# A change to a kernel

A Trainium2 kernel in raw Bass. Each change is traced through the code before it is run; then its result is given, and at the end why.

## The inputs

From the reference program:

~~~python
D_MODEL = 1024
BATCH = 1
SEQ = 256
DEPTH = 2
CHUNK = 64
N_META = 16
D_MIX = D_MODEL
D_POOL = D_MIX // 4
D_CONV = D_MIX // 4
D_RET = D_MIX - D_POOL - D_CONV
POOL_WINDOWS = (2, 4, 8, 16)
N_POOL_GROUPS = len(POOL_WINDOWS)
POOL_GROUP = D_POOL // N_POOL_GROUPS
CONV_WIDTH = 31
RET_HEADS = 4
RET_HEAD_DIM = D_RET // RET_HEADS
ROPE_BASE = 10000.0
D_FF = ((8 * D_MODEL // 3 + 63) // 64) * 64
D_IN = D_POOL + 2 * D_CONV + 4 * D_RET
DEEPNORM_ALPHA = (2.0 * DEPTH) ** 0.25
DEEPNORM_BETA = (8.0 * DEPTH) ** -0.25
LN_EPS = 1e-5
HEAD_DIM = 64
Q_BLOCK = 128
EPS = 1e-6
NEG_INF = -1e30
A_HEADS = 8
A_PATTERNS = ((128, 1), (512, 4), (2048, 16))
B_HEADS = 4
B_DK = 64
B_DV = 128
B_GATE_RANK = 16
B_GATE_TAU = 16.0
B_CHUNK = 64
C_HEADS = 8
C_KV_HEADS = 2
C_WINDOW = 128
D_HEADS = 8
D_Q_RANK = 384
D_KV_RANK = 256
D_NOPE = 64
D_ROPE = 32
D_V = 64
D_FF_2 = -(-8 * D_MODEL // (3 * 256)) * 256
L0_IN = sum(L0_IN_SIZES)
L0_MIX = A_HEADS * HEAD_DIM + B_HEADS * B_DV
def setup_inputs(seed=0):
    out = dict(first_inputs(seed))
    for name, value in second_inputs(seed + 1).items():
        if name != "x":
            out[name + "_2"] = value
    return out
def setup_inputs(seed=0):
    import zlib
    import numpy as np
    out = dict(_drawn_inputs(seed))
    spreads = {}
    factors = {'conv_db': 3.476,
     'conv_ln_b': 6.91,
     'norm_ffn_post_2': 3.329,
     'gla_norm_2': 3.473,
     'mla_q_norm_2': 8.0,
     'mla_kv_norm_2': 7.509}
    for name, (base, spread) in spreads.items():
        noise = np.random.default_rng([zlib.crc32(name.encode()), seed]).standard_normal(out[name].shape)
        drawn = base * np.exp(spread * noise) if base else spread * noise
        out[name] = __import__('jax').numpy.asarray(drawn.astype(out[name].dtype))
    for name, factor in factors.items():
        out[name] = (out[name] * factor).astype(out[name].dtype)
    return out
~~~

## The kernel

This version passes the check below. Parts that the changes do not touch are left out, as marked.

~~~python
from contextlib import ExitStack
import numpy as np
import concourse.bass as bass
from concourse import mybir
F32 = mybir.dt.float32
F32R = mybir.dt.float32r
I32 = mybir.dt.int32
ALU = mybir.AluOpType
ACT = mybir.ActivationFunctionType
AX = mybir.AxisListType
P = 128
D = 1024
KD = D // P
META = 16
SEQ = 256
T = META + SEQ
LAYERS = 2
FT = 22
# ... lines 19 to 25 left out
UP_BLOCKS = 2 * KD
DOWN_BLOCKS = FT
SLOT = DOWN_BLOCKS * P
FFN_CHUNKS = FT + KD
IN_GROUPS = [2] * 10 + [1] * 2
OUT_CHUNKS = KD // 2
# ... lines 32 to 45 left out
class Seen:
    def __init__(self):
        self.n = {}
    def at(self, sem, ahead):
        return self.n.get(sem.name, 0) + ahead
    def skip(self, sem, by):
        self.n[sem.name] = self.n.get(sem.name, 0) + by
    def next(self, sem, by=1):
        self.skip(sem, by)
        return self.at(sem, 0)
class Stream:
# ... lines 57 to 59 left out
    def value(self, ahead, pairs=0, plus=0):
        return pairs * 2 + (self.c + ahead + plus)
    def loads(self, ahead, pairs=0):
        return pairs * 16 + ((self.c + ahead) // 2 + 1) * 16
    def slot(self, ahead):
        return (self.c + ahead) % 2
    def wslot(self, ahead):
        return (self.c + ahead + self.flip) % 2
# ... lines 68 to 78 left out
def pairs_of(eng, n, step, done=2):
    for c in range(done):
        step(c // 2, c % 2, False)
    with eng.Fori(done // 2, n // 2 - 1) as i:
# ... lines 83 to 86 left out
def forward(nc, a):
    with ExitStack() as ctx:
        cursor = [-(-nc.sbuf_base // 32) * 32]
        limit = nc.sbuf_usable_end
        T4 = T * 4
        S = SEQ
        def place(name, shape, dt=F32, offset=None):
            if offset is None:
                offset = cursor[0]
                cursor[0] += -(-int(np.prod(shape[1:])) * 4 // 32) * 32
                assert cursor[0] <= limit, (name, cursor[0], limit)
            return nc.alloc_sbuf_tensor_at(name, list(shape), dt, offset=offset)
        def placer(take):
            return lambda name, shape, dt=F32: place(name, shape, dt, take(int(np.prod(shape[1:])) * 4))
        raw = place("raw", [P, 2, SLOT])
        w_hi = place("w_hi", [P, 2, SLOT], F32R)
        w_lo = place("w_lo", [P, 2, SLOT], F32R)
        h = place("h", [P, KD, T])
        h_hi = place("h_hi", [P, KD * T], F32R)
        h_lo = place("h_lo", [P, KD * T], F32R)
        y_at = cursor[0]
        y = place("y", [P, KD, T])
        sq_at = cursor[0]
        sq = place("sq", [P, KD, T])
        ghi_at = cursor[0]
        g_hi = place("g_hi", [P, FT, T], F32R)
# ... lines 113 to 118 stand in the diff
        uvec = place("uvec", [P, NU])
        sinks = place("sinks", [P, 8])
        eps = place("eps", [P, 3])
        wgb = place("wgb", [P, 2 * DEFER, 2])
        xstat = place("xstat", [P, 3, 20])
        std = place("std", [P, T])
        rstd = place("rstd", [P, T])
        acc = place("acc", [P, T])
        sig_at = cursor[0]
        sig = place("sig", [P, 2, T])
        gf = place("gf", [P, 2, T])
        decay_at = cursor[0]
        decay = place("decay", [P, 3, HEADS, T])
# ... lines 132 to 135 left out
        rest_at = cursor[0]
        spans = ((ghi_at + KD * T4, glo_at), (glo_at + KD * T4, g_end), (rest_at, limit))
# ... lines 138 to 146 left out
        one = placer(region((ghi_at + KD * T4, glo_at), (glo_at + KD * T4, g_end), (late_end, limit)))
# ... lines 148 to 159 left out
        q_ffn = place("q_ffn", [P, 2, 2, T], offset=ghi_at + 16 * T4)
        q_in = place("q_in", [P, 2, 2, T], offset=sig_at)
        smalls = placer(region((sq_at, sq_at + KD * T4)))
# ... lines 163 to 170 left out
        o_std = place("o_std", [P, 2, T], offset=sq_at + 6 * T4)
        x_tok = place("x_tok", [P, 3, D], offset=ghi_at)
# ... lines 173 to 192 left out
        both = placer(both_at)
# ... lines 194 to 236 left out
        ps = [ctx.enter_context(nc.psum_tensor(f"bank{i}", [P, 512], F32)) for i in range(8)]
        def sem(name):
            return ctx.enter_context(nc.semaphore(name))
# ... lines 240 to 259 left out
        y_ready = sem("y_ready")
# ... lines 261 to 367 left out
        gla_std = sem("gla_std")
        gla_done = sem("gla_done")
        c_sqd = sem("c_sqd")
        c_var = sem("c_var")
        c_std = sem("c_std")
        c_nrm = sem("c_nrm")
        c_hi = sem("c_hi")
        c_ready = sem("c_ready")
        qd_ready = sem("qd_ready")
        qd_copied = sem("qd_copied")
        qd_roped = sem("qd_roped")
        kn_ready = sem("kn_ready")
        kn_copied = sem("kn_copied")
        vd_ready = sem("vd_ready")
        vd_copied = sem("vd_copied")
        kd_ready = sem("kd_ready")
        out_t = sem("out_t")
        out_c = sem("out_c")
        stored = sem("stored")
        dve_seq = sem("dve_seq")
        act_seq = sem("act_seq")
        block = ctx.enter_context(nc.Block())
        def hs(buf, k, lo=0, n=T):
            return buf[:, k * T + lo:k * T + lo + n]
        def us(buf, k, lo=0, n=T):
            return buf[:, k * U + lo:k * U + lo + n]
        def ucol(buf, col):
            return buf[:].rearrange("p (k u) -> p k u", u=U)[:, :, col]
        def half(buf, hd, lo, n):
            return buf[64 * (hd % 2):64 * (hd % 2) + 64, hd // 2, lo:lo + n]
        def both_tiles(row, lo=0):
            return row[:, lo:T].rearrange("p (a n) -> p a n", a=1).broadcast_to([P, 2, T - lo])
# ... lines 400 to 417 left out
        def _(sp):
# ... lines 419 to 424 left out
            def load(src, blocks, ahead, pairs=0):
                slot = st.slot(ahead)
                sp.wait_ge(w_ready, st.value(ahead, pairs, 1))
                sp.dma_start(raw[:, slot, 0:blocks * P], src).then_inc(loaded[slot], 16)
            def ffn(i):
                for name, n, blocks in (("up_w", FT, UP_BLOCKS), ("down_w", KD, DOWN_BLOCKS)):
                    src = a[name].rearrange("f c p n -> (f c) p n")
                    ahead = 0
                    if i == 0 and name == "up_w":
# ... lines 434 to 437 left out
                        ahead = 1
                    with sp.Fori(ahead, n // 2) as c:
                        for j in range(2):
                            load(src[bass.ds(c * 2 + i * n + j, 1)].rearrange("a p n -> (a p) n"), blocks, j, c)
                    st.c += n
            def straight(chunks):
                for i, (src, blocks) in enumerate(chunks):
                    load(src, blocks, i)
                st.c += len(chunks)
            for l in range(LAYERS):
                ffn(l * 2)
                straight([(a["in_w"][l, c, :, 0:n * KD * P], n * KD) for c, n in enumerate(IN_GROUPS)])
                straight([(a["out_w"][l, c], 2 * KD) for c in range(OUT_CHUNKS)])
                ffn(l * 2 + 1)
            straight([(a["even_w"][c, :, 0:n * KD * P], n * KD) for c, n in enumerate(EVEN_GROUPS)])
            straight([(a["out_w"][2, c], 2 * KD) for c in range(OUT_CHUNKS)])
            ffn(4)
            straight([(a["odd_w"][c, :, 0:n * KD * P], n * KD) for c, n in enumerate(ODD_GROUPS)])
            straight([(a["ukv_w"], 16)] + [(a["uq_w"][c], 12) for c in range(2)])
            straight([(a["out_w"][3, c], 2 * KD) for c in range(OUT_CHUNKS)])
# ... lines 458 to 465 left out
        def _(pool):
# ... lines 467 to 473 left out
            def add_tiles(ready, source, n, tiles=KD - 1):
                for m in range(1, tiles):
# ... lines 476 to 478 left out
                    pool.tensor_tensor(acc[:, 0:n], acc[:, 0:n] if m > 1 else source[:, 0, 0:n], source[:, m, 0:n],
                                       ALU.add).then_inc(acc_added if m < tiles - 1 else acc_ready, 1)
                seen.skip(ready, KD)
            def residual_sums(taken):
# ... lines 483 to 487 left out
                for k in range(1, KD):
                    pool.wait_ge(y_ready, seen.at(y_ready, k + 1))
                    if k > 1:
                        pool.wait_ge(acc_added, seen.next(acc_added))
                    pool.tensor_tensor(acc[:, lo:], acc[:, lo:] if k > 1 else y[:, 0, lo:], y[:, k, lo:], ALU.add)\
# ... lines 493 to 496 left out
                    pool.tensor_tensor(acc2[:, lo:], acc2[:, lo:] if k > 1 else sqb[:, 0, lo:], sqb[:, k % 2, lo:],
                                       ALU.add)\
                        .then_inc(acc2_added if k < KD - 1 else acc2_ready, 1)
                seen.skip(y_ready, KD)
# ... lines 501 to 533 left out
                add_tiles(squared, sq, S)
                add_tiles(squared, sq, S, KD)
                add_tiles(squared, sq, S)
        @block.tensor
        def _(pe):
            seen, st, first = Seen(), Stream(), First()
            def mm3(out, w, x, first, last):
                pe.matmul(out, w[0], x[0], start=first, stop=False)
                pe.matmul(out, w[0], x[1], start=False, stop=False)
                return pe.matmul(out, w[1], x[0], start=False, stop=last)
            def wpair(slot, b, n=1):
                return w_hi[:, slot, b * P:(b + n) * P], w_lo[:, slot, b * P:(b + n) * P]
            def hpair(k, lo=0, n=T):
# ... lines 547 to 552 stand in the diff
                for k in range(KD):
                    pe.wait_ge(squared, seen.next(squared))
                    last = pe.matmul(ps[7][:, 0:n], ones[:], sq[:, k, 0:n], start=k == 0, stop=k == KD - 1)
                last.then_inc(var_ready, 1)
            def output_sum(n):
                pe.wait_ge(acc_ready, seen.next(acc_ready))
                pe.matmul(ps[7][:, 0:n], ones[:], acc[:, 0:n], start=True, stop=False)
                seen.skip(y_ready, KD)
                pe.wait_ge(squared, seen.next(squared, KD))
                pe.matmul(ps[7][:, 0:n], ones[:], sq[:, KD - 1, 0:n], start=False, stop=True).then_inc(var_ready, 1)
            def shift():
                pe.wait_ge(y0_ready, seen.at(y0_ready, 1))
                pe.matmul(ps[6][:, first.lo:T], ones[:], y[:, 0, first.lo:], start=True, stop=True).then_inc(m0_ready, 1)
# ... lines 566 to 573 left out
            def first_chunk(tiles, banks, n, slot, half=False):
                for k in range(KD):
# ... lines 576 to 578 left out
                    lasts = [mm3(bank[:, first.lo:n], wpair(slot, k * tiles + e), hpair(k, first.lo, n - first.lo),
                                 k == 0, k == KD - 1)
                             for e, bank in zip(range(tiles), banks)]
                return lasts
            def shifted_tile(bank, slot, tiles, e, leads):
                for k in range(KD):
# ... lines 585 to 588 left out
                    last = mm3(bank[:, first.lo:U], wpair(slot, k * tiles + e), upair(k), k == 0, k == KD - 1)
# ... lines 590 to 596 left out
            def first_pair():
                pe.wait_ge(w_ready, chunk_is_split(1))
                weights = (wpair(st.wslot(0), 0, UP_BLOCKS), (wx_hi, wx_lo))
                for k in range(KD):
                    pe.wait_ge(u_ready, seen.next(u_ready))
                    for c, (hi, lo) in enumerate(weights):
                        for e in range(2):
                            b = (2 * k + e) * P
                            last = mm3(ps[2 * c + e][:, 0:S], (hi[:, b:b + P], lo[:, b:b + P]), hpair(k, 0, S),
# ... lines 606 to 609 left out
            def ffn_s():
                first_pair()
                def up(i, j, c=None):
# ... lines 613 to 620 left out
                    for e in range(2):
                        for k in range(KD):
                            last = mm3(ps[b + e][:, 0:S], wpair(st.wslot(j), 2 * k + e), hpair(k, 0, S),
# ... lines 624 to 629 left out
                with pe.Fori(3, FT // 2) as i:
                    up(i, 0)
                    up(i, 1)
                st.c += FT
                seen.skip(up_free, FT)
                ffn_down(S)
            def ffn_down(n):
                def down(i, j):
                    slot = st.wslot(j)
                    pe.wait_ge(w_ready, chunk_is_split(j, i))
                    if not isinstance(i, int) or i:
                        pe.wait_ge(y_ready, seen.at(y_ready, i * 2 + (j - 1)))
                    if isinstance(i, int) and (i, j) == (0, 0):
                        pe.wait_ge(g_ready, seen.at(g_ready, FT - 2))
# ... lines 644 to 659 stand in the diff
                    seen.skip(y_ready, KD)
                    seen.skip(y0_ready, 1)
                else:
                    output_sum(n)
            def ffn(n=T, shifted=0, prelude=False):
                def up(i, j, c=None):
                    slot = st.wslot(j)
                    if prelude and c == 0:
                        pe.wait_ge(half_ready, 1)
                    else:
                        pe.wait_ge(w_ready, chunk_is_split(j, i))
                    if shifted and c in (4, 5):
# ... lines 672 to 674 left out
                    if c is not None and c < shifted:
                        for e in range(2):
                            last = shifted_tile(ps[2 * c + e], slot, 2, e, (c, e) == (0, 0))
                    elif c == shifted:
# ... lines 679 to 681 left out
                        last = first_chunk(2, ps[b:b + 2], n, slot, prelude)[-1]
                    else:
                        for e in range(2):
                            for k in range(KD):
                                last = mm3(ps[2 * j + e][:, first.lo:n], wpair(slot, 2 * k + e),
# ... lines 687 to 689 left out
                ahead = 6 if shifted else 2
                for c in range(ahead):
                    up(c // 2, c % 2, c)
                with pe.Fori(ahead // 2, FT // 2) as i:
                    up(i, 0)
                    up(i, 1)
                st.c += FT
                seen.skip(up_free, FT)
                ffn_down(n)
            def project_first(tiles, n=T, ready=mix_ready):
                if 0 in tiles:
                    pe.wait_ge(w_ready, chunk_is_split(0))
# ... lines 702 to 709 stand in the diff
            def project_out(n=T):
                for c in range(1, OUT_CHUNKS):
                    pe.wait_ge(w_ready, chunk_is_split(c))
                    for e in range(2):
                        if n == T and c == 1:
                            pe.wait_ge(y0_ready, seen.at(y0_ready, e + 1))
# ... lines 716 to 723 stand in the diff
                st.c += OUT_CHUNKS
                if n == T:
                    seen.skip(y_ready, KD)
                    seen.skip(y0_ready, 2)
                else:
                    output_sum(n)
            def in_tiles(sizes, order, by_token, tokens, banks, copied, n, between, shifted=0):
                z = 0
                def bank(z):
                    return ps[z if shifted and z < 8 else z % banks]
                def bank_is_free(z):
                    if not shifted:
# ... lines 736 to 739 left out
                for c, tiles in enumerate(sizes):
                    pe.wait_ge(w_ready, chunk_is_split(c))
                    slot = st.wslot(c)
                    if c < shifted:
                        for e in range(tiles):
                            bank_is_free(z)
                            shifted_tile(bank(z), slot, tiles, e, z == 0)\
# ... lines 747 to 749 left out
                    if c == shifted:
# ... lines 751 to 754 left out
                        lasts = first_chunk(tiles, [bank(z + e) for e in range(tiles)], n, slot)
                    if order[z] in by_token:
                        for e in range(2):
                            bank_is_free(z + e)
                        for t, m in enumerate(tokens):
                            out, o = bank(z + t // 2), (t % 2) * 2 * P
                            for k in range(KD):
                                last = mm3(out[0:m, o:o + 2 * P], hpair(k, t * P, m), wpair(slot, 2 * k, 2),
# ... lines 763 to 765 left out
                    else:
                        for e in range(tiles):
                            bank_is_free(z)
                            if c == shifted:
                                last = lasts[e]
                            elif e and order[z] in ODD_TOKEN and sizes is ODD_GROUPS:
                                for t in range(2):
                                    for k in range(KD):
                                        last = mm3(bank(z)[:, t * 2 * P:(t + 1) * 2 * P], hpair(k, t * P, P),
                                                   wpair(slot, 2 * k, 2), k == 0, k == KD - 1)
                            else:
                                for k in range(KD):
                                    last = mm3(bank(z)[:, 0:n], wpair(slot, k * tiles + e), hpair(k, 0, n),
# ... lines 779 to 787 left out
            for k in range(KD):
                if k >= 6:
                    pe.wait_ge(h_ready, k - 5)
                for t, (lo, m) in enumerate(KTOK):
# ... lines 792 to 794 left out
            for l in range(LAYERS):
# ... lines 796 to 822 left out
                def scores(hd):
                    for t, (lo, m) in enumerate(KTOK):
# ... lines 825 to 829 left out
                def values(hd):
                    if hd >= 2:
                        pe.wait_ge(ret_oc, seen.at(ret_oc, hd - 1))
                    for t, (lo, m) in enumerate(KTOK):
# ... lines 834 to 977 left out
            def scores(u):
# ... lines 979 to 990 left out
                for e, hd in enumerate(range(8)[heads]):
# ... lines 992 to 1011 left out
            def weighted(u):
# ... lines 1013 to 1020 left out
                for e, hd in enumerate(range(8)[heads]):
# ... lines 1022 to 1038 left out
            def between(c):
                if c == 2:
                    pe.wait_ge(sum_in, seen.next(sum_in))
                elif c == 3:
# ... lines 1043 to 1048 left out
                    for g, (k0, n) in enumerate(((0, 3), (3, 2))):
# ... lines 1050 to 1060 left out
            for c in range(2, len(ODD_GROUPS)):
                pe.wait_ge(w_ready, chunk_is_split(c))
                for e in range(2):
# ... lines 1064 to 1068 left out
                    bank, slot = ps[z if z < 8 else (2, 3, 0, 1)[z - 8]], st.wslot(c)
                    if ODD_ORDER[z] in ODD_TOKEN:
                        for t in range(2):
                            for k in range(KD):
                                last = mm3(bank[:, t * 2 * P:(t + 1) * 2 * P], hpair(k, t * P, P),
                                           wpair(slot, 2 * k, 2), k == 0, k == KD - 1)
                    else:
                        for k in range(KD):
                            last = mm3(bank[:, 0:S], wpair(slot, 2 * k + e), hpair(k, 0, S), k == 0, k == KD - 1)
# ... lines 1078 to 1083 left out
            def latent(k, lo, n):
                return g_hi[:, k, lo:lo + n], g_lo[:, k, lo:lo + n]
            pe.wait_ge(w_ready, chunk_is_split(0))
            pe.wait_ge(c_ready, 5)
            for j in range(4):
                if j >= 2:
                    pe.wait_ge(kn_copied, j - 1)
                for k in range(2):
                    last = mm3(ps[j % 2][:, 0:S], wpair(st.wslot(0), 8 * k + j), latent(3 + k, 0, S), k == 0, k == 1)
# ... lines 1093 to 1095 left out
            for t in range(2):
                pe.wait_ge(kn_copied, 3 + t)
                for k in range(2):
                    last = mm3(ps[t][:, 0:512], latent(3 + k, t * P, P), wpair(st.wslot(0), 8 * k + 4, 4),
# ... lines 1100 to 1102 left out
            for z in range(8):
# ... lines 1104 to 1110 left out
                for k in range(3):
                    last = mm3(ps[z % 2][:, 0:S], wpair(st.wslot(1 + c), 3 * e + k), latent(k, 0, S), k == 0, k == 2)
# ... lines 1113 to 1137 left out
        def _(act):
            seen, st, first = Seen(), Stream(), First()
            def split_next(blocks, pairs=0, ahead=1, spare=False, part=None):
                if blocks:
                    slot, into = st.slot(ahead), w_hi[:, st.wslot(ahead)]
                    if spare:
                        into = wx_hi
                    act.wait_ge(loaded[slot], st.loads(ahead, pairs))
                    if part is not None:
                        act.wait_ge(chunk_used, st.value(ahead, pairs, -1))
                    elif not spare:
                        act.wait_ge(chunk_used, st.value(ahead, pairs))
                    lo = part * blocks // 2 * P if part else 0
                    hi = blocks // 2 * P if part == 0 else blocks * P
                    last = act.activation(into[:, lo:hi], raw[:, slot, lo:hi], ACT.Copy)
# ... lines 1153 to 1165 left out
            def shifted_tile(l, i, k):
                lo = first.lo
                act.wait_ge(y_ready, seen.next(y_ready))
# ... lines 1169 to 1236 left out
            def square_tile(m):
                act.wait_ge(y_ready, seen.at(y_ready, m + 1))
                f = bass.ds(m, 1)
                act.activation(sq[:, f, 0:S], y[:, f, 0:S], ACT.Square).then_inc(squared, 1)
            def ffn(after, n=T, l=None, i=None, norm=None):
# ... lines 1242 to 1254 left out
                def up(i, j, last):
                    c = 2 * i + j if isinstance(i, int) else None
# ... lines 1257 to 1267 left out
                pairs_of(act, FT, up, 6 if norm is not None else 2)
                st.c += FT
                seen.skip(g_hi_done, FT)
# ... lines 1271 to 1277 left out
                else:
                    def down(i, j, last):
                        split_next(after if last else DOWN_BLOCKS, i, j + 1)
                        square_tile(i * 2 + j)
                    pairs_of(act, KD, down)
                    st.c += KD
                    seen.skip(y_ready, KD)
            def ffn_s(after):
# ... lines 1286 to 1290 left out
                def up(i, j, last):
                    c = 2 * i + j if isinstance(i, int) else None
                    if c == 0:
                        return
                    split_next(DOWN_BLOCKS if c is not None and c >= FT - 2 else UP_BLOCKS, i, j + 2)
# ... lines 1296 to 1301 left out
                pairs_of(act, FT, up, 6)
                st.c += FT
                seen.skip(g_hi_done, FT)
                seen.skip(q_ready, FT)
                def down(i, j, last):
                    c = 2 * i + j if isinstance(i, int) else None
                    if last:
                        return
                    if c == KD - 2:
                        return
                    split_next(DOWN_BLOCKS, i, j + 2)
                    square_tile(i * 2 + j)
                pairs_of(act, KD, down)
# ... lines 1315 to 1317 left out
                seen.skip(y_ready, KD)
            def tile_is_ready(ahead, e, tiles):
                if e == tiles - 1:
                    act.wait_ge(chunk_used, st.value(ahead, 0, 2))
                else:
                    act.wait_ge(tile_ready, seen.next(tile_ready))
            def in_tiles(sizes, order, by_token, banks, after, copy, before=lambda c: None, shifted=0):
# ... lines 1325 to 1327 left out
                for c, tiles in enumerate(sizes):
# ... lines 1329 to 1344 left out
            def mix_split(k, n):
                act.activation(g_hi[:, k, first.lo:n], y[:, k, first.lo:n], ACT.Copy,
                               scale=BRANCH_MIX if n == T else 1.0)\
                    .then_inc(mix_hi, 1)
            def project_out(n=T, l=None):
                for c in range(OUT_CHUNKS):
                    if n < T and c + 1 == OUT_CHUNKS:
# ... lines 1352 to 1355 left out
                    if c:
                        split_next(2 * KD if c + 1 < OUT_CHUNKS else UP_BLOCKS, 0, c + 1)
# ... lines 1358 to 1363 left out
                seen.skip(tile_ready, OUT_CHUNKS)
                st.c += OUT_CHUNKS
                if n < T:
                    seen.skip(y_ready, KD)
# ... lines 1368 to 1371 left out
            for t, (_, m) in enumerate(KTOK):
# ... lines 1373 to 1580 left out
            def weights(u):
# ... lines 1582 to 1585 left out
                for e, hd in enumerate(range(8)[heads]):
# ... lines 1587 to 1594 left out
            def high_part(p, t):
                act.wait_ge(od_tt, 2 * p + t + 1)
                act.activation(g_hi[:, 4 * p:4 * p + 4, t * P:(t + 1) * P],
# ... lines 1598 to 1613 left out
            for g, width in enumerate((384, 256)):
# ... lines 1615 to 1624 left out
            for k in range(5):
                act.wait_ge(c_nrm, k + 1)
                act.activation(g_hi[:, k, 0:S], cqkv[:, k, :], ACT.Copy).then_inc(c_hi, 1)
            split_next(16, 0, 6)
            weights(0)
# ... lines 1630 to 1632 left out
            weights(1)
            for j in range(4):
# ... lines 1635 to 1637 left out
                if j % 2:
                    weights(2 + j // 2)
            for t in range(2):
# ... lines 1641 to 1645 left out
                if t == 0:
                    weights(4)
            split_next(12, 0, 2)
            weights(5)
            sink_weights(0)
            weights(6)
            split_next(2 * KD, 0, 3)
            weights(7)
            weights(8)
            weights(9)
            high_part(0, 0)
            sink_weights(1)
            weights(10)
            weights(11)
# ... lines 1660 to 1662 left out
            for u in range(12, 16):
                weights(u)
# ... lines 1665 to 1675 left out
        def _(dve):
# ... lines 1677 to 1680 left out
            def split_next(blocks, pairs=0, ahead=1, spare=False):
                if blocks:
                    slot, n = st.slot(ahead), blocks * P
                    hi, lo = (wx_hi, wx_lo) if spare else (w_hi[:, st.wslot(ahead)], w_lo[:, st.wslot(ahead)])
                    dve.wait_ge(w_hi_done, st.value(ahead, pairs, 1))
                    dve.tensor_tensor(lo[:, 0:n], raw[:, slot, 0:n], hi[:, 0:n].bitcast(F32), ALU.subtract)\
# ... lines 1687 to 1692 left out
            def shift_tiles(taken):
# ... lines 1694 to 1697 left out
                for k in range(taken):
                    dve.scalar_tensor_tensor(y[:, k, lo:], ps[6][:, lo:T], -1.0 / P, y[:, k, lo:], ALU.mult, ALU.add)\
                        .then_inc(y_ready, 1)
            def take_tile(k, bank, taken):
                lo = first.lo
                if k < taken:
                    dve.tensor_tensor(y[:, k, lo:], h[:, k, lo:], bank[:, lo:T], ALU.add).then_inc(y0_ready, 1)
                else:
                    dve.wait_ge(hm_ready, seen.next(hm_ready))
                    dve.tensor_tensor(y[:, k, lo:], h[:, k, lo:], bank[:, lo:T], ALU.add).then_inc(y_ready, 1)
# ... lines 1708 to 1756 left out
            def deferred_norm(c, q, w, banks, free):
# ... lines 1758 to 1762 left out
                for e in range(2):
                    last = dve.scalar_tensor_tensor(q[:, e, lo:], mu[:, lo:], wgb[:, w + e, 0:1], banks[e][:, lo:T],
                                                    ALU.mult, ALU.add)
# ... lines 1766 to 1790 left out
            def deviation_in():
                dve.wait_ge(var_ready, seen.next(var_ready))
                dve.scalar_tensor_tensor(dev[:], ps[7][:, 0:S], 1.0 / D, var_e[:], ALU.mult, ALU.add)\
                    .then_inc(dev_in, 1)
            def new_residual(col, scaled, blocks):
# ... lines 1796 to 1802 left out
                copy_tile(bass.ds(KD - 1, 1), ps[5])
# ... lines 1804 to 1810 left out
                for k in range(KD):
# ... lines 1812 to 1817 left out
                    dve.scalar_tensor_tensor(xk(k), y[:, k, 0:S], uvec[:, col + k:col + k + 1], xk(k),
                                             ALU.mult, ALU.add).then_inc(v_ready, 1)
# ... lines 1820 to 1825 left out
                dve.scalar_tensor_tensor(dev[:], ps[7][:, 0:S], 1.0 / D, var_e[:], ALU.mult, ALU.add)\
# ... lines 1827 to 1837 left out
                    two = h[:, 2 * j:2 * j + 2, META:T]
                    last = dve.tensor_tensor(two, two, row, ALU.mult)
                if part:
                    link(last)
            def post_norm(col):
                deviation_in()
                copy_tile(bass.ds(KD - 1, 1), ps[5])
                inverse_std(S)
                for k in range(KD + 1):
                    if k < KD:
                        scaled(k, y[:, k, 0:S], col)
                    if k:
                        dve.wait_ge(normed, seen.next(normed))
# ... lines 1851 to 1856 stand in the diff
                    if deferred and c is not None and c < DEFER:
                        if c == 0:
                            renormalise(take)
                            gated(0)
                            split_next(UP_BLOCKS, 0, 5)
                            take(2)
                            gated(1)
                            gated(2)
                        return
                    b = 2 * c if deferred and c == DEFER else 2 * j
                    if c not in ((DEFER, DEFER + 1) if deferred else (0,)):
                        split_next(DOWN_BLOCKS if last else UP_BLOCKS, i, j + 1)
                    dve.wait_ge(silu_ready, seen.at(silu_ready, i * 2 + (j + 1)))
# ... lines 1870 to 1873 left out
                    f = bass.ds(i * 2 + j, 1)
                    hi = g_hi[:, f, lo:n].rearrange("p a n -> p (a n)")
                    dve.tensor_copy(hi, gf[:, j, lo:n]).then_inc(g_hi_done, 1)
                    dve.wait_ge(g_hi_done, seen.at(g_hi_done, i * 2 + (j + 1)))
                    dve.tensor_tensor(g_lo[:, f, lo:n].rearrange("p a n -> p (a n)"), gf[:, j, lo:n],
# ... lines 1879 to 1881 left out
                def gated(c):
# ... lines 1883 to 1885 left out
                    link(dve.scalar_tensor_tensor(gf[:, j, lo:], q_ffn[:, j, 1, lo:], wgb[:, 2 * j + 1, 1:2],
                                                  sig[:, j, lo:], ALU.add, ALU.mult))
                    dve.tensor_scalar(g_hi[:, c, lo:], gf[:, j, lo:], BRANCH_FFN, None, ALU.mult).then_inc(g_hi_done, 1)
                    dve.wait_ge(g_hi_done, seen.at(g_hi_done, c + 1))
                    dve.scalar_tensor_tensor(g_lo[:, c, lo:], gf[:, j, lo:], BRANCH_FFN, g_hi[:, c, lo:].bitcast(F32),
                                             ALU.mult, ALU.subtract).then_inc(g_ready, 1)
                def down(i, j, last):
                    split_next(after if last else DOWN_BLOCKS, i, j + 1)
                    dve.wait_ge(chunk_used, st.value(j, i, 2))
                    copy_tile(bass.ds(i * 2 + j, 1), ps[4 + j])
                pairs_of(dve, FT, up, 6 if deferred else 2)
                for s in (silu_ready, up_free, g_hi_done):
                    seen.skip(s, FT)
                st.c += FT
# ... lines 1900 to 1909 left out
                else:
                    pairs_of(dve, KD, down)
                st.c += KD
            def ffn_s(after):
# ... lines 1914 to 1917 left out
                def product(i, j, c):
# ... lines 1919 to 1922 left out
                    f = bass.ds(i * 2 + j, 1)
                    hi = g_hi[:, f, 0:S].rearrange("p a n -> p (a n)")
                    dve.tensor_copy(hi, gf[:, j, 0:S]).then_inc(g_hi_done, 1)
                    dve.wait_ge(g_hi_done, seen.at(g_hi_done, i * 2 + (j + 1)))
                    dve.tensor_tensor(g_lo[:, f, 0:S].rearrange("p a n -> p (a n)"), gf[:, j, 0:S],
                                      hi.bitcast(F32), ALU.subtract).then_inc(g_ready, 1)
                def up(i, j, last):
                    c = 2 * i + j if isinstance(i, int) else None
# ... lines 1931 to 1938 left out
                    gate(i, j, c)
                    if c != 2:
                        split_next(DOWN_BLOCKS if c is not None and c >= FT - 2 else UP_BLOCKS, i, j + 2)
                    product(i, j, c)
                pairs_of(dve, FT, up, 6)
                for s in (silu_ready, up_free, g_hi_done):
                    seen.skip(s, FT)
                st.c += FT
                def down(i, j, last):
                    c = 2 * i + j if isinstance(i, int) else None
                    if last:
                        return
# ... lines 1951 to 1957 stand in the diff
                st.c += KD
            def project_out(n=T, l=None, restore=False):
                for c in range(OUT_CHUNKS):
                    if c and (n == T or c + 1 < OUT_CHUNKS):
                        split_next(2 * KD if c + 1 < OUT_CHUNKS else UP_BLOCKS, 0, c + 1)
                    if n < T and restore and c < 2:
                        true_residual(c)
                    if n == T and c == 1:
                        shift_tiles(2)
                    if n == T and c:
                        shifted_tile(l, 1, 2 * c - 2)
                        shifted_tile(l, 1, 2 * c - 1)
                    for e in range(2):
                        if n < T and (c, e) == (OUT_CHUNKS - 1, 1):
                            continue
                        if e:
                            dve.wait_ge(chunk_used, st.value(c, 0, 2))
                        else:
                            dve.wait_ge(tile_ready, seen.next(tile_ready))
# ... lines 1977 to 1983 stand in the diff
                    shifted_tile(l, 1, KD - 2)
                    shifted_tile(l, 1, KD - 1)
                st.c += OUT_CHUNKS
            def mix_split(tiles, n):
                lo = first.lo
                for k in tiles:
                    dve.wait_ge(mix_hi, seen.next(mix_hi))
                    dve.scalar_tensor_tensor(g_lo[:, k, lo:n], y[:, k, lo:n], BRANCH_MIX if n == T else 1.0,
                                             g_hi[:, k, lo:n].bitcast(F32), ALU.mult, ALU.subtract)\
                        .then_inc(mix_ready, 1)
            dve.memset(eps[:, 0:1], LN_EPS).then_inc(w_ready, 2)
            dve.memset(eps[:, 1:2], RMS_EPS).then_inc(chunk_used, 1)
            dve.memset(eps[:, 2:3], LN_EPS / ALPHA ** 2).then_inc(up_free, 2)
            dve.memset(ones[:], 1.0).then_inc(consts_set, 1)
            seen.skip(up_free, 2)
            for t, (_, m) in enumerate(KTOK):
                dve.wait_ge(x_loaded[t], 16 if t else 32)
# ... lines 2001 to 2004 left out
            for t, (_, m) in enumerate(KTOK):
# ... lines 2006 to 2009 left out
                if t == 1:
                    dve.wait_ge(xscale_ready, 2)
                    dve.tensor_scalar(x_tok[:, 1, :], x_tok[:, 1, :], xstat[:, 1, 15:16], xstat[:, 1, 16:17],
                                      ALU.mult, ALU.add).then_inc(xn_ready[1], 1)
# ... lines 2014 to 2022 left out
            for l in range(LAYERS):
# ... lines 2024 to 2026 left out
                def pool_windows():
                    W = 16 + T
                    src = xpad
                    for i, w in enumerate((1, 2, 4, 8)):
                        dst = win[i % 3]
                        link(dve.tensor_tensor(dst[:, :, 2 * w - 1:W], src[:, :, 2 * w - 1:W],
                                               src[:, :, w - 1:W - w], ALU.add))
# ... lines 2034 to 2039 left out
                def conv_tap(i):
                    u, w = upad[:, 0, i:i + T], vcol(l, V_DW + i)
                    out = acc[:] if i % 2 else conv_y[:, 0, :]
                    if i == 0:
                        ins = dve.tensor_scalar(out, u, w, vcol(l, V_CDB), ALU.mult, ALU.add)
                    elif i == 1:
                        ins = dve.tensor_scalar(out, u, w, None, ALU.mult)
                    else:
                        ins = dve.scalar_tensor_tensor(out, u, w, out, ALU.mult, ALU.add)
# ... lines 2049 to 2051 left out
                    if i == TAPS - 1:
                        dve.tensor_tensor(conv_y[:, 0, :], conv_y[:, 0, :], acc[:], ALU.add).then_inc(conv_done, 1)
                def rope(i):
# ... lines 2055 to 2057 left out
                    dve.tensor_tensor(dst, qk_raw[:, i % 2, :], qk_swap[:, i % 2, :], ALU.add)\
# ... lines 2059 to 2074 left out
                for c, tiles in enumerate(IN_GROUPS):
# ... lines 2076 to 2094 left out
                for j in range(2):
                    dve.scalar_tensor_tensor(conv_y[:, j, :], ps[6][:, 0:T], -1.0 / (2 * P), conv_y[:, j, :],
                                             ALU.mult, ALU.add).then_inc(conv_cent, 1)
# ... lines 2098 to 2101 left out
                for i in range(HEADS + 4):
                    if i < HEADS:
                        for t, (lo, m) in enumerate(KTOK):
# ... lines 2105 to 2112 left out
                    if 0 <= i - 2 < HEADS:
                        hd = i - 2
                        dve.wait_ge(ret_mean, seen.next(ret_mean))
                        dve.scalar_tensor_tensor(o_c[:, hd, :], ps[6][:, 0:T], -1.0 / P, o_c[:, hd, :],
                                                 ALU.mult, ALU.add).then_inc(ret_cent, 1)
# ... lines 2118 to 2167 left out
            def sloped(rel):
                def add(banks, b, t, j, keys):
                    for e in range(2):
                        last = dve.scalar_tensor_tensor(att_s[:, b, e, 1:1 + keys], rel[:, t, 0:keys],
                                                        2.0 ** -(2 * j + e + 1), banks[e][:, 0:keys],
                                                        ALU.mult, ALU.add)
                    return last
                return add
            def dilated(banks, b, t, j, keys):
                link(sloped(rel_a)(banks, b, t, j, keys))
                for e in range(2):
                    last = dve.tensor_tensor(att_s[:, b, e, 1:1 + keys], att_s[:, b, e, 1:1 + keys],
                                             logc[:, t, 0:keys], ALU.add)
                return last
            def causal(banks, b, t, j, keys):
                for e in range(2):
                    last = dve.tensor_tensor(att_s[:, b, e, 1:1 + keys], banks[e][:, 0:keys],
                                             mask_d[:, t, 0:keys], ALU.add)
# ... lines 2186 to 2201 left out
            def then(c):
                if c == 6:
                    dve.wait_ge(gate_log, 1)
                    for j in range(2):
                        last = dve.tensor_scalar(za[:, j, :], ps[3][:, j * S:(j + 1) * S],
                                                 uvec[:, U_GATEB + j:U_GATEB + j + 1], 0.0, ALU.add, ALU.min)
                    link(last)
                    link(dve.tensor_tensor(za[:], za[:], zb[:], ALU.subtract))
                    for j in range(2):
                        last = dve.tensor_tensor_scan(bc[:, j, :], scan_m[:], za[:, j, :], 0.0, ALU.mult, ALU.add)
# ... lines 2212 to 2243 left out
            for n in (1, 2):
                for j in range(2):
                    last = dve.scalar_tensor_tensor(state[:, n, j, :], state[:, n - 1, j, :], dec[:, j, n:n + 1],
                                                    ps[4 + n][:, j * P:(j + 1) * P], ALU.mult, ALU.add)
# ... lines 2248 to 2270 left out
            def largest(u):
# ... lines 2272 to 2281 left out
                for e, hd in enumerate(range(8)[heads]):
                    last = dve.scalar_tensor_tensor(att_s[:, b, e, 0:keys], rel_c[:, t, 0:keys], 2.0 ** -(hd + 1),
                                                    bank[:, e * S:e * S + keys], ALU.mult, ALU.add)
# ... lines 2285 to 2295 left out
            def sink_terms(t):
                dve.tensor_tensor(o_sink[:, t, :], o_max[:, t, :], sinks[:], ALU.add).then_inc(sink_in, 1)
            def by_sums(p, t):
                i = 2 * p + t
                dve.wait_ge(od_exp, 4 * i + 4)
                if p == 0:
                    dve.wait_ge(sink_exp, t + 1)
                    link(dve.tensor_tensor(o_sum[:, i, :], o_sum[:, i, :], o_sink[:, t, :], ALU.add))
# ... lines 2304 to 2309 left out
            def low_part(p, t):
                dve.wait_ge(od_hi, 2 * p + t + 1)
                hi = g_hi[:, 4 * p:4 * p + 4, t * P:(t + 1) * P]
                dve.tensor_tensor(g_lo[:, 4 * p:4 * p + 4, t * P:(t + 1) * P],
# ... lines 2314 to 2335 left out
            for hd in range(8):
                last = dve.tensor_tensor(kd[64:128, hd, :], rt[64:128, 0, :], rt[64:128, 1, :], ALU.add)
# ... lines 2338 to 2347 left out
            for k in range(5):
                dve.wait_ge(c_hi, k + 1)
                dve.tensor_tensor(g_lo[:, k, 0:S], cqkv[:, k, :], g_hi[:, k, 0:S].bitcast(F32),
# ... lines 2351 to 2412 left out
def tables():
# ... lines 2414 to 2420 left out
    seen = chunk[:, None] <= chunk[None, :]
    d = np.where(seen[None], gamma[:, None, None] ** dist[None], 0.0) * P ** -0.5
    dk = np.zeros((P, 3, HEADS, T))
    for i, (lo, m) in enumerate(KTOK):
# ... lines 2425 to 2431 left out
    for g, w in enumerate((2, 4, 8, 16)):
# ... lines 2433 to 2468 left out
def in_chunks(w, groups, order):
# ... lines 2470 to 2472 left out
    for c, n in enumerate(groups):
# ... lines 2474 to 2476 left out
def up_layout(gate, up):
    f = FT * P
    g, u = blocks(padded(gate, D, f)), blocks(padded(up, D, f))
    return np.stack([g, u], axis=3).reshape(FT, P, UP_BLOCKS * P)
def down_layout(w):
    return blocks(padded(w, FT * P, D)).reshape(KD, P, DOWN_BLOCKS * P)
def columns(v):
    return v.reshape(-1, P).T
def lay_out(i):
    a = {}
    dff = i["ffn1_w2"].shape[1]
    up, down = [], []
    for l in range(LAYERS):
        for n in ("ffn1", "ffn2"):
            w = i[n + "_w13"][l]
            up.append(up_layout(w[:, :dff], w[:, dff:]))
            down.append(down_layout(i[n + "_w2"][l]))
    for l in range(2):
        up.append(up_layout(i["ffn_w_gate_2"][l], i["ffn_w_up_2"][l]))
        down.append(down_layout(i["ffn_w_down_2"][l]))
    a["up_w"], a["down_w"] = np.stack(up), np.stack(down)
# ... lines 2498 to 2541 left out
    for l in range(2):
        for n, name in enumerate(("norm_mix_pre_2", "norm_mix_post_2", "norm_ffn_pre_2", "norm_ffn_post_2")):
# ... lines 2544 to 2568 left out
~~~

## The check

Each version is built for the chip and then run in the instruction-level simulator with its race detector on. The run must end, and the outputs must be finite and agree with the reference within bounds. A version can fail by a data race, a semaphore race, a deadlock, NaN or inf, wrong values, a read of memory that it has not written, or a refusal by the build. The simulator fills memory that was never written with NaN and refuses most reads of bytes that still belong to an earlier tile.

## Change 1, to the kernel above

~~~diff
--- before.py
+++ after.py
@@ -113,6 +113,7 @@
         glo_at = cursor[0]
         g_lo = place("g_lo", [P, FT, T], F32R)
         g_end = cursor[0]
+        g_both = place("g_both", [P, 2, FT, T], F32R, ghi_at)
         ones = place("ones", [P, P])
         ident = place("ident", [P, P])
         vec = place("vec", [P, LAYERS, NV])
@@ -547,6 +548,13 @@
                 return hs(h_hi, k, lo, n), hs(h_lo, k, lo, n)
             def gpair(k, n):
                 return g_hi[:, k, first.lo:n], g_lo[:, k, first.lo:n]
+            def wide(bank, w, k, first, last):
+                def by_high():
+                    return pe.matmul(bank[:, :], w[0], g_both[:, :, k, 0:S], start=first, stop=last)
+                if first:
+                    by_high()
+                end = pe.matmul(bank[:, 0:S], w[1], g_hi[:, k, 0:S], start=False, stop=False)
+                return end if first else by_high()
             def chunk_is_split(ahead, pairs=0):
                 return st.value(ahead, pairs, 3)
             def squares_sum(n=T):
@@ -644,16 +652,20 @@
                     for k in range(FT):
                         if isinstance(i, int) and (i, j, k) == (0, 0, FT - 2):
                             pe.wait_ge(g_ready, seen.at(g_ready, FT))
-                        last = mm3(ps[4 + j][:, first.lo:n], wpair(slot, k), gpair(k, n),
-                                   k == 0, k == FT - 1)
+                        if n == S and not (isinstance(i, int) and (i, j) == (KD // 2 - 1, 1)):
+                            last = wide(ps[4 + j], wpair(slot, k), k, k == 0, k == FT - 1)
+                        else:
+                            last = mm3(ps[4 + j][:, first.lo:n], wpair(slot, k), gpair(k, n), k == 0, k == FT - 1)
                         if n == T and isinstance(i, int) and (i, j, k) == (0, 1, 3):
                             shift()
                     last.then_inc(chunk_used, 1)
                 down(0, 0)
                 down(0, 1)
-                with pe.Fori(1, KD // 2) as i:
+                with pe.Fori(1, KD // 2 - 1) as i:
                     down(i, 0)
                     down(i, 1)
+                down(KD // 2 - 1, 0)
+                down(KD // 2 - 1, 1)
                 st.c += KD
                 seen.skip(g_ready, FT)
                 if n == T:
@@ -702,8 +714,12 @@
                 for k in tiles:
                     if ready is not None:
                         pe.wait_ge(ready, seen.next(ready))
-                    lasts = [mm3(ps[4 + e][:, first.lo:n], wpair(st.wslot(0), e * KD + k), gpair(k, n),
-                                 k == 0, k == KD - 1) for e in range(2)]
+                    weights = [wpair(st.wslot(0), e * KD + k) for e in range(2)]
+                    if n == S:
+                        lasts = [wide(ps[4 + e], w, k, k == 0, k == KD - 1) for e, w in enumerate(weights)]
+                    else:
+                        lasts = [mm3(ps[4 + e][:, first.lo:n], w, gpair(k, n), k == 0, k == KD - 1)
+                                 for e, w in enumerate(weights)]
                 if KD - 1 in tiles:
                     lasts[0].then_inc(tile_ready, 1)
                     lasts[1].then_inc(chunk_used, 1)
@@ -716,8 +732,11 @@
                         else:
                             pe.wait_ge(y_ready, seen.at(y_ready, 2 * c + e - 1))
                         for k in range(KD):
-                            last = mm3(ps[4 + e][:, first.lo:n], wpair(st.wslot(c), e * KD + k), gpair(k, n),
-                                       k == 0, k == KD - 1)
+                            weights = wpair(st.wslot(c), e * KD + k)
+                            if n == S and (c, e) != (OUT_CHUNKS - 1, 1):
+                                last = wide(ps[4 + e], weights, k, k == 0, k == KD - 1)
+                            else:
+                                last = mm3(ps[4 + e][:, first.lo:n], weights, gpair(k, n), k == 0, k == KD - 1)
                             if n == T and (c, e, k) == (1, 0, 3):
                                 shift()
                         last.then_inc(chunk_used if e else tile_ready, 1)
@@ -1851,6 +1870,9 @@
                         dve.tensor_tensor(xk(k - 1), xk(k - 1), y[:, k - 1, 0:S], ALU.add).then_inc(x_ready, 1)
             def copy_tile(m, bank):
                 dve.tensor_copy(y[:, m, 0:S].rearrange("p a n -> p (a n)"), bank[:, 0:S]).then_inc(y_ready, 1)
+            def add_halves(m, bank):
+                dve.tensor_tensor(y[:, m, 0:S].rearrange("p a n -> p (a n)"), bank[:, 0:S], bank[:, S:2 * S], ALU.add)\
+                    .then_inc(y_ready, 1)
             def ffn(after, n=T, l=None, i=None, deferred=False):
                 def up(i, j, last):
                     c = 2 * i + j if isinstance(i, int) else None
@@ -1951,7 +1973,7 @@
                     if c != KD - 2:
                         split_next(DOWN_BLOCKS, i, j + 2)
                     dve.wait_ge(chunk_used, st.value(j, i, 2))
-                    copy_tile(bass.ds(i * 2 + j, 1), ps[4 + j])
+                    add_halves(bass.ds(i * 2 + j, 1), ps[4 + j])
                     if c in (0, 1):
                         true_residual(c)
                 pairs_of(dve, KD, down)
@@ -1977,7 +1999,7 @@
                         if n == T:
                             take_tile(2 * c + e, ps[4 + e], 2)
                         else:
-                            copy_tile(bass.ds(2 * c + e, 1), ps[4 + e])
+                            add_halves(bass.ds(2 * c + e, 1), ps[4 + e])
                             if c + 1 == OUT_CHUNKS:
                                 split_next(UP_BLOCKS, 0, c + 1)
                 if n == T:
~~~

### Trace

1. Hunks in order.
- Hunk 1: adds `g_both`, `[P, 2, FT, T]` F32R at `ghi_at`, an alias over `g_hi` and `g_lo`.
- Hunk 2: adds `wide`. It writes all 512 columns of a bank by `w[0]` times `g_both[:, :, k, 0:S]`, and adds `w[1]` times `g_hi` to columns 0:S.
- Hunk 3: `ffn_down` uses `wide` on banks 4 and 5 when `n == S`, except tile (3, 1). The `Fori` becomes 1..2, with i = 3 peeled.
- Hunk 4: `project_first` uses `wide` for both banks when `n == S`.
- Hunk 5: `project_out` uses `wide` except for (3, 1).
- Hunk 6: adds `add_halves`, a Vector `tensor_tensor` of `bank[:, 0:S]` and `bank[:, S:2 * S]` into `y`, incrementing `y_ready`.
- Hunks 7 and 8: two `copy_tile` calls become `add_halves`.

2. Does `g_both` cover the two buffers exactly? `g_hi` takes FT * T * 4 = 22 * 272 * 4 = 23936 bytes per partition. 23936 / 32 = 748, so `place` adds no padding and `glo_at` = `ghi_at` + 23936. The outer step of `g_both` is 22 * 272 = 5984 elements = 23936 bytes. Index (0, k) is therefore `g_hi[k]` and index (1, k) is `g_lo[k]`. An offset is passed, so `cursor` does not move and no space is added. The total is 47872 bytes, ending at `g_end`. This closes.

3. Who writes those bytes before the first read? For the feed-forward, `tensor_copy(hi, ...)` increments `g_hi_done`, and the subtract into `g_lo` increments `g_ready` afterwards. At (0, 0) the tensor engine waits `seen.at(g_ready, FT - 2)` = 20 more, then at k = 20 waits for 22. Tiles 0..19 are covered by the first wait and tiles 20 and 21 by the second. The old `mm3` read `g_lo[k]` at the same k, in its second matmul. `wide` reads it in `by_high`, still after the same wait. For `project_first`, the wait on `ready` stands before both forms. In `mix_split`, `mix_ready` is incremented by the `g_lo` write. The waits on the `ready is None` path are in left-out lines.

4. Is the accumulation right? At k = 0, `by_high` with start=True clears the bank and overwrites 512 columns: hi·hi in 0:256 and hi·lo in 256:512. Then `w[1]` times `g_hi` adds into 0:256. In a middle trip, k = 10, the low-weight product is added first, then `by_high` adds to all 512 columns. At k = 21 the low-weight product comes first and `by_high` carries stop=True. The returned instruction is the last one issued in every case, so `then_inc(chunk_used)` sits on the final matmul. The Trainium skill (TensorE page) states that matmuls start and complete in program order, so the increment covers both. The sum of the halves is w_hi·g_hi + w_lo·g_hi + w_hi·g_lo, the same three products. Correct.

5. Is the moving operand legal? It is 2 * 256 = 512 columns against a 512 limit, the output is one bank of 512 fp32, and the partition step is in dim 0 only. The output pattern is 2-D against a 3-D moving operand with equal element counts. Whether the builder compares ranks is not shown. No failure follows from a printed line.

6. Do loop counts agree after peeling? Previously i ran 0, then 1, 2, 3. Now 0, then `Fori(1, 3)` gives 1 and 2, then int 3. At i = 3, j = 0 the wait is `y_ready` at 6 - 1 = 5, and at j = 1 it is 6, as before. Bank 4 at (3, 0) was last read by tile 4, whose increment is the fifth. Bank 5 at (3, 1) was last read by tile 5, the sixth. The special conditions that stood before the change name (0, 0) and (0, 1), so int 3 triggers none of them; the new one names (3, 1). For n = T only unrolling changes. Closes.

7. Do producers and consumers agree per tile? In `ffn_s`, Vector `down` returns on `last` (tile 7) and calls `add_halves` for tiles 0..6. The tensor engine uses `wide` for 0..6 and `mm3` for 7. Tile 7 is taken by `copy_tile(bass.ds(KD - 1, 1), ps[5])` in `new_residual` and `post_norm`, reading 0:S only. In `project_out`, Vector skips (3, 1) and the tensor engine uses `mm3` there. Tiles 0 and 1 come from `project_first` by `wide` and are read by `add_halves`. The `down` of the Vector `ffn` still uses `copy_tile`. It would lose a half if called with n = S, but the calls are left out and `ffn_s` is the printed S form.

8. Are the new bank accesses ordered? The upper half of bank 4 is written after the same `y_ready` wait as the lower half, and `add_halves` reads both halves before that increment. It reads after `chunk_used` or `tile_ready`. Some earlier readers of the upper halves of banks 4 and 5 before `project_first` are in left-out attention lines.

9. Is `add_halves` itself legal? Its inputs are `bank[:, 0:S]` and `bank[:, S:2 * S]`, where `bank` is `ps[4 + j]` or `ps[4 + e]`, made by `nc.psum_tensor`. Both are tensor inputs from PSUM, and neither is a [P, 1] scalar. The Trainium skill (PSUM page) states that a VectorE instruction may take at most one tensor input from PSUM, and that with two the chip reads the second as zeros without an error. `tensor_tensor` is not one of the excepted match pairs. The other Vector reads of PSUM that are printed have one PSUM tensor each, for example `y[:, k, lo:], h[:, k, lo:], bank[:, lo:T]`, or `ps[6]` with `y`. So this is a new kind of operand pair, and the hardware rule is broken on every call.

10. How does the break show? A check at build or verification refuses it before anything runs. If nothing checks it and the simulator follows the silicon, the w_hi·g_lo half is dropped. `y` then carries only the rounding of `g_hi`, a small finite error. If the simulator simply adds both, the values are right by step 4. Whether the builder carries the check is not shown.

11. Weighing. The aliasing, bits, counts and waits close. The certain fault is the pair of PSUM inputs in `add_halves`. A refusal at build would be met first, with wrong values second and a pass possible if neither tool enforces the rule. The forecast is that the build refuses `dve.tensor_tensor(..., bank[:, 0:S], bank[:, S:2 * S], ALU.add)`.

Verdict before the run: the build refuses it (chance of passing: 21 in 100).

### Result

The version was refused by the build.

~~~text
AssertionError: tensor_tensor: in0 and in1 cannot both be in PSUM; an instruction reads at most one non-scalar input from PSUM (copy one to SBUF first)
  line 1694, in forward: @block.vector
  line 2288, in _: project_out(S)
  line 2002, in project_out: add_halves(bass.ds(2 * c + e, 1), ps[4 + e])
  line 1874, in add_halves: dve.tensor_tensor(y[:, m, 0:S].rearrange("p a n -> p (a n)"), bank[:, 0:S], bank[:, S:2 * S], ALU.add)\
~~~

## Trying a fix

Step 9 found it: the message's `in0` and `in1` are `bank[:, 0:S]` and `bank[:, S:2 * S]` at line 1874, reached from line 2002. A repair can bring one half into SBUF first, with a counted wait valid in both callers, one of which runs in a `Fori`.

~~~diff
--- before.py
+++ after.py
@@ -386,4 +386,5 @@
         out_c = sem("out_c")
         stored = sem("stored")
+        low_half_in = sem("low_half_in")
         dve_seq = sem("dve_seq")
         act_seq = sem("act_seq")
@@ -1871,7 +1872,9 @@
             def copy_tile(m, bank):
                 dve.tensor_copy(y[:, m, 0:S].rearrange("p a n -> p (a n)"), bank[:, 0:S]).then_inc(y_ready, 1)
-            def add_halves(m, bank):
-                dve.tensor_tensor(y[:, m, 0:S].rearrange("p a n -> p (a n)"), bank[:, 0:S], bank[:, S:2 * S], ALU.add)\
-                    .then_inc(y_ready, 1)
+            def add_halves(i, j, bank):
+                tile = y[:, bass.ds(i * 2 + j, 1), 0:S].rearrange("p a n -> p (a n)")
+                dve.tensor_copy(tile, bank[:, 0:S]).then_inc(low_half_in, 1)
+                dve.wait_ge(low_half_in, seen.at(low_half_in, i * 2 + (j + 1)))
+                dve.tensor_tensor(tile, tile, bank[:, S:2 * S], ALU.add).then_inc(y_ready, 1)
             def ffn(after, n=T, l=None, i=None, deferred=False):
                 def up(i, j, last):
@@ -1974,9 +1977,10 @@
                         split_next(DOWN_BLOCKS, i, j + 2)
                     dve.wait_ge(chunk_used, st.value(j, i, 2))
-                    add_halves(bass.ds(i * 2 + j, 1), ps[4 + j])
+                    add_halves(i, j, ps[4 + j])
                     if c in (0, 1):
                         true_residual(c)
                 pairs_of(dve, KD, down)
                 st.c += KD
+                seen.skip(low_half_in, KD - 1)
             def project_out(n=T, l=None, restore=False):
                 for c in range(OUT_CHUNKS):
@@ -2000,5 +2004,5 @@
                             take_tile(2 * c + e, ps[4 + e], 2)
                         else:
-                            add_halves(bass.ds(2 * c + e, 1), ps[4 + e])
+                            add_halves(c, e, ps[4 + e])
                             if c + 1 == OUT_CHUNKS:
                                 split_next(UP_BLOCKS, 0, c + 1)
@@ -2007,4 +2011,6 @@
                     shifted_tile(l, 1, KD - 1)
                 st.c += OUT_CHUNKS
+                if n < T:
+                    seen.skip(low_half_in, KD - 1)
             def mix_split(tiles, n):
                 lo = first.lo
~~~

Each Vector instruction now reads one PSUM tensor, and the add waits for the copy it reads. `y_ready` still follows both bank reads. Every caller handles seven tiles, matching `KD - 1`. The added semaphore brings a count and a total that could exceed the supply. Left-out attention readers of the upper halves of banks 4 and 5 could still race, but likely finish before `project_first`. A pass is more likely than not. Chance of passing: 76 in 100.

The patched version read memory that it had not written, or went out of bounds.

~~~text
RuntimeError: Attempt to read data for sbuf tensor g_both_59 (id: 16) accessed memory that's potentially conflicting with
  - g_hi_57 (line 98, 
~~~

### A second try, on top of the first

The first fault is gone: the build accepts `add_halves`, and another fault that it hid now shows in the simulator. The message, cut after "line 98,", refuses a read through `g_both_59` because its bytes potentially conflict with `g_hi_57`. Line 98 is the allocation inside `place`. `g_both` is a third allocation at `ghi_at`. `tensor_copy(hi, ...)`, `mix_split` and the subtracts write its bytes only through `g_hi` and `g_lo`, while `by_high` in `wide` reads them as `g_both[:, :, k, 0:S]`. Nothing writes through `g_both`, so equal addresses do not make it their owner. The change's `place("g_both", ..., ghi_at)` sets this off. A repair has to give writers and readers one allocation. Making `g_hi` and `g_lo` views of `g_both` does so for every use at once, at the same addresses.

~~~diff
--- before.py
+++ after.py
@@ -110,9 +110,8 @@
         sq = place("sq", [P, KD, T])
         ghi_at = cursor[0]
-        g_hi = place("g_hi", [P, FT, T], F32R)
-        glo_at = cursor[0]
-        g_lo = place("g_lo", [P, FT, T], F32R)
+        g_both = place("g_both", [P, 2, FT, T], F32R)
+        glo_at = ghi_at + FT * T4
         g_end = cursor[0]
-        g_both = place("g_both", [P, 2, FT, T], F32R, ghi_at)
+        g_hi, g_lo = g_both[:, 0], g_both[:, 1]
         ones = place("ones", [P, P])
         ident = place("ident", [P, P])
~~~

Writes and reads now go through one tensor, so the bytes that `by_high` reads belong to `g_both`. The total stays 47872 bytes, and `glo_at` and `g_end` keep their values. The risks are a left-out use that needs `g_hi` as a whole tensor, and a check that judges the spread read by its full extent, where other tiles share the bytes between. A race over the upper halves of banks 4 and 5 could also still be hidden. A pass is somewhat likelier than not. Chance of passing: 68 in 100.

The patched version passed the check.

The run confirms that both faults are gone; the patched version was not run on a chip. The copy, the counted wait and the one-PSUM-input add cure the operand fault. Making `g_hi` and `g_lo` views keeps addresses and instructions, so that part only satisfies the ownership check. The race that the forecasts feared from left-out readers of banks 4 and 5 was not reported. Nothing of the change is given up.

## Why change 1 failed

Two rules decide the case. The builder, like the Trainium skill's PSUM page, allows a VectorE elementwise instruction at most one tensor input from PSUM. Before the change `copy_tile` read a single bank slice, and all three products were summed in its columns 0:S, so no second input was needed. The change put the same add with two PSUM inputs in `down` of `ffn_s`.

The second rule is the simulator's: it refuses most reads of bytes that it still assigns to another tile, however exactly the addresses match. Before the change `mm3` read each buffer through the name that wrote it, which kept `g_hi` and `g_lo` within this rule.

The rules differ in kind. The first describes an operand pair that the chip misreads, and its cure is a changed instruction sequence. The second concerns how the simulator assigns bytes to allocations, and its cure is one allocation with two views.

On a chip. The build refuses this version, so no program exists and nothing reaches a chip.

The trace in hindsight. The forecast was right. Step 9 decided it and holds. The result settles the doubt left in step 10, whether the builder carries the check: it does, so wrong values or a pass for this version are excluded.

The trace missed a second fault. Step 2 compared addresses and sizes and closed, but did not ask through which allocation the bytes are written and read. Step 11 then counted the aliasing as closed. It also held a pass possible if neither tool enforced the operand rule, although the read through `g_both` would still have been refused. The first try repeated that gap, and its run showed the fault.

Step 5 left open whether the builder compares ranks in `wide`; the patched version keeps those matmul operands and passes, so that doubt closes. Steps 3, 7 and 8 left waits, calls and earlier bank readers to left-out lines, and the check reported nothing against them in the patched version.

To carry over. When a change splits a matmul result over two parts of PSUM and adds them on VectorE, check the memory of both tensor inputs of the new add. If one part is copied to SBUF first, also check that the add waits for that copy and that the wait counts match the tiles handled per call. When a new tensor is laid over existing buffers, check through which allocation the bytes are written and read, as well as their addresses.
